# A change to a kernel

A Trainium2 kernel in raw Bass. Each change is traced through the code before it is run; then its result is given, and at the end why.

## The inputs

From the reference program:

~~~python
D_MODEL = 2048
BATCH = 1
SEQ = 512
DEPTH = 1
HEAD_DIM = D_MODEL // 16
N_HEADS_MOBA = 6
N_HEADS_FOX = 6
N_HEADS_MEM = 4
W_MOBA = N_HEADS_MOBA * HEAD_DIM
W_FOX = N_HEADS_FOX * HEAD_DIM
W_MEM = N_HEADS_MEM * HEAD_DIM
MIX_WIDTH = W_MOBA + W_FOX + W_MEM
IN_WIDTH = 4 * W_MOBA + 4 * W_FOX + N_HEADS_FOX + 2 * W_MEM
N_MEM = 256
MOBA_BLOCK = 256
MOBA_TOPK = 3
MOBA_Q_CHUNK = 16
FOX_Q_BLOCK = 128
T5_BUCKETS = 32
T5_MAX_DIST = 128
EPS = 1e-6
NEG = -1e30
kernel_name = "hybrid_moba_fox_memory_parallel_heads"
_drawn_inputs = setup_inputs
def setup_inputs(seed: int = 0) -> dict:
    key = jax.random.key(seed)
    ks = jax.random.split(key, 11)
    f32 = jnp.float32
    x = jax.random.normal(ks[0], (BATCH, SEQ, D_MODEL), f32)
    mem = jax.random.normal(ks[1], (BATCH, N_MEM, D_MODEL), f32)
    w_in = jax.random.normal(ks[2], (DEPTH, D_MODEL, IN_WIDTH), f32) * D_MODEL ** -0.5
    b_forget = 2.0 + 0.5 * jax.random.normal(ks[3], (DEPTH, N_HEADS_FOX), f32)
    w_mem_kv = jax.random.normal(ks[4], (DEPTH, D_MODEL, 2 * W_MEM), f32) * D_MODEL ** -0.5
    w_out = jax.random.normal(ks[5], (DEPTH, MIX_WIDTH, D_MODEL), f32) * MIX_WIDTH ** -0.5
    g_pre = 1.0 + 0.1 * jax.random.normal(ks[6], (DEPTH, D_MODEL), f32)
    g_post = 1.0 + 0.1 * jax.random.normal(ks[7], (DEPTH, D_MODEL), f32)
    g_mem = 1.0 + 0.1 * jax.random.normal(ks[8], (DEPTH, D_MODEL), f32)
    rel_bias = 0.5 * jax.random.normal(ks[9], (N_HEADS_MOBA, T5_BUCKETS), f32)
    return {"x": x, "mem": mem, "w_in": w_in, "b_forget": b_forget, "w_mem_kv": w_mem_kv,
            "w_out": w_out, "g_pre": g_pre, "g_post": g_post, "g_mem": g_mem,
            "rel_bias": rel_bias}
def setup_inputs(seed=0):
    import zlib
    import numpy as np
    out = dict(_drawn_inputs(seed))
    spreads = {}
    factors = {'g_mem': 2.897}
    for name, (base, spread) in spreads.items():
        noise = np.random.default_rng([zlib.crc32(name.encode()), seed]).standard_normal(out[name].shape)
        drawn = base * np.exp(spread * noise) if base else spread * noise
        out[name] = jnp.asarray(drawn.astype(out[name].dtype))
    for name, factor in factors.items():
        out[name] = (out[name] * factor).astype(out[name].dtype)
    return out
~~~

## The kernel

This version passes the check below. Parts that the changes do not touch are left out, as marked.

~~~python
import math
from contextlib import ExitStack
import numpy as np
import concourse.bass as bass
from concourse import mybir
F32 = mybir.dt.float32
F32R = mybir.dt.float32r
BF16 = mybir.dt.bfloat16
ALU = mybir.AluOpType
ACTF = mybir.ActivationFunctionType
AX_X = mybir.AxisListType.X
P = 128
D = 2048
S = 512
# ... lines 15 to 17 left out
QB = S // P
NMEM = 256
MB = NMEM // P
# ... lines 21 to 35 left out
RAW = 6
RING = 3
OUT_RING = 5
SUMS = 3
# ... lines 40 to 42 left out
PRODUCTS = 7
OPERANDS = MEM_PIECES + PRODUCTS * PAIRS
PIECES = MEM_PIECES + 4 * PAIRS
OCH = D // 512
OUT_GROUPS = OCH // 2
SUBS = KH // 2
TILES = MB + QB
LAST_TILE = NAB - 1 - KH
TOK_A, TOK_B, TOK_C, TOK_D, TOK_E, TOK_F, TOK_G = range(7)
R11, R21, R22, R12 = range(4)
WHOLE = {TOK_A: 0, TOK_D: 1, TOK_F: 2}
LATE = {TOK_B: 0, TOK_C: 1, TOK_E: 2, TOK_G: 3}
Y_PART = {TOK_A: (0, 0), TOK_B: (0, 0), TOK_D: (1, 0), TOK_E: (0, 1), TOK_F: (1, 1), TOK_G: (1, 0)}
Y_ORDER = [TOK_A, TOK_D, TOK_B, TOK_C, TOK_E, TOK_G, TOK_F]
LATE_ORDER = [TOK_B, TOK_C, TOK_E, TOK_G]
PIECE_OF = {TOK_A: R11, TOK_D: R12, TOK_G: R22}
SUM_OF = {TOK_B: 0, TOK_C: 1, TOK_E: 2, TOK_F: 3}
SUM_USER = [TOK_B, TOK_C, TOK_E, TOK_F]
DRAM_SUM = {TOK_B: ((1, 0), (1, 1)), TOK_C: (None, (0, 0)), TOK_E: ((0, 0), (1, 0)), TOK_F: (None, (0, 1))}
CHAINED = {TOK_C: TOK_B, TOK_F: TOK_C}
SUM_QUARTERS = [(g, i, j) for i in (TOK_B, TOK_E, TOK_C, TOK_F) for g in (0, 1) for j in range(4)]
# ... lines 64 to 70 stand in the diff
SERIES = [1.0 / (2 * k + 1) for k in range(8, 0, -1)]
LOW_AT = [P * i * (i + 1) // 2 for i in range(QB - 1)]
MASK_PARTS = QB + QB - 2
def quarters_of(p):
    return [n for n in range(len(SUM_QUARTERS)) if 2 + 3 * n // 4 == p]
def operand(p, i):
    return MEM_PIECES + PRODUCTS * p + i
def piece(p, j):
    return MEM_PIECES + 4 * p + j
OUT_PRODUCTS = [(0, TOK_A), (0, TOK_D), (1, TOK_A)] + [
    (g, i) for g in range(OUT_GROUPS) for i in (TOK_B, TOK_C, TOK_E, TOK_F) + ((TOK_D,) if g else ()) + (TOK_G,)]
STEPS = [(g, i, j) for g, i in OUT_PRODUCTS for j in ((0, 2, 3, 1) if (g, i) == (0, TOK_D) else range(SUBS))]
STEP_OF = {step: n for n, step in enumerate(STEPS)}
OUT_PART = {TOK_A: (0, 0), TOK_D: (0, 1), TOK_G: (1, 1)}
LAST_STEPS = len(STEPS) - SUBS
X_AFTER = (LAST_STEPS - 5, LAST_STEPS - 1)
FINISH_DURING = {LAST_STEPS - SUBS + 1: (0, 2), LAST_STEPS - SUBS + 2: (1, 3)}
def out_operand(step):
    return OPERANDS + STEP_OF[step]
def out_piece(step):
    return PIECES + STEP_OF[step]
# ... lines 92 to 128 left out
def build(nc, x, mem, w_in, b_forget, w_mem_kv, w_out, g_pre, g_post, g_mem, rel_bias, buckets, out):
    ctx = ExitStack()
    with ctx:
# ... lines 132 to 140 left out
        raw, raw_at = place("raw", [P, RAW, PW], F32)
        ring, ring_at = place("ring", [P, RING, 2, PW], F32R)
        sums, ws_at = place("sums", [P, SUMS, PW], F32)
# ... lines 144 to 165 left out
        stat, _ = place("stat", [P, 6, 8], F32)
# ... lines 167 to 170 left out
        stage, _ = place("stage", [P, 4, D], F32, at=ws_at)
# ... lines 172 to 199 left out
        def token_f32(i):
            return parts_f32[:, LATE[i], :, 1] if i in LATE else whole_f32[:, WHOLE[i], :, 1]
# ... lines 202 to 236 left out
        raw_landed = [sem(f"raw_landed{i}") for i in range(RAW)]
# ... lines 238 to 257 left out
        lo_done = sem("lo_done")
        sum_done = sem("sum_done")
        used = sem("used")
        mem_free = sem("mem_free")
        squares_done = sem("squares_done")
        root_done = sem("root_done")
        stat_step = sem("stat_step")
        tile_scaled = sem("tile_scaled")
        bank_turned = sem("bank_turned")
# ... lines 267 to 270 left out
        whole_ready = sem("whole_ready")
        parts_made = sem("parts_made")
        late_f32 = sem("late_f32")
        late_hi = sem("late_hi")
        late_ready = sem("late_ready")
# ... lines 276 to 347 left out
        def raw_tile(m):
            return raw[:, m % RAW]
        def sum_tile(p, s):
            return sums[:, (4 * p + s) % SUMS]
# ... lines 352 to 388 left out
        last_head = ABHead(NAB - 1)
        @block.sync
        def _(sp):
            def load_tile(t):
                if t == 4:
                    sp.wait_ge(bank_turned, 8)
                    sp.wait_ge(squares_done, 1)
                if t == 5:
                    sp.wait_ge(mem_squared, 1)
                sp.dma_start(stage[:, t % 4], token_tile(t)).then_inc(stage_landed[t - MB], 16)
            def load_memory(half):
                cols = slice(D // 2 * half, D // 2 * (half + 1))
                for i in range(MB):
                    sp.dma_start(stage[:, i, cols], token_tile(i)[:, cols]).then_inc(mem_landed[i][half], 16)
            def load(m, src):
                before = m - RAW
                if before >= PIECES:
                    sp.wait_ge(lo_done, out_operand(STEPS[before - PIECES]) + 1)
                elif before >= MEM_PIECES:
                    p, j = divmod(before - MEM_PIECES, 4)
                    if j == R22:
# ... lines 410 to 415 stand in the diff
                             ).then_inc(raw_landed[m % RAW], 16)
            for t in range(STRIPS_MEM):
                for half in range(2):
                    if t == 0:
                        load_memory(half)
                    load(2 * t + half, w_kv_v[:, KH * half:KH * (half + 1), P * t:P * (t + 1)])
                    if 2 * t + half in LOAD_AFTER:
                        load_tile(LOAD_AFTER[2 * t + half])
                if t == 4:
                    sp.dma_start(relT[0:BUCKETS], rel_bias.rearrange("h b -> b h"),
                                 allow_slow_non_contiguous=True).then_inc(rel_landed, 16)
                    sp.dma_start(hot[:], buckets).then_inc(rel_landed, 16)
                    sp.dma_start(bfor[:], b_forget.rearrange("a h -> h a"),
                                 allow_slow_non_contiguous=True).then_inc(forget_landed, 16)
                    sp.dma_start(wf_raw[:], w_in_v[:, :, COL_F:COL_F + NB]).then_inc(forget_landed, 16)
            def store_y(head):
                sp.wait_ge(y_raw, head.hh + 1)
                sp.dma_start(y_dram[P * head.y_tile:P * (head.y_tile + 1), :], ybuf[:]).then_inc(y_stored, 16)
            def load_bias(head):
                a = head.a
                if a > 0:
                    sp.wait_ge(negmax_ready, head.scores)
# ... lines 438 to 441 left out
                sp.dma_start(bias[:], src).then_inc(bias_landed, 16)
            def copy_quarter(n):
                g, i, j = SUM_QUARTERS[n]
                if n > 1:
                    sp.wait_ge(sum_added, 16 * (n - 1))
                src = sum_dram[g, CHAINED[i]] if i in CHAINED else w_out_block(g, *DRAM_SUM[i][0])
                sp.dma_start(rows_of(sum_dram[g, i], j), rows_of(src, j)).then_inc(sum_copied[n % 2], 16)
            for p in range(PAIRS):
                one, two = columns(p)
                pieces = [(one, 0), (two, 0), (two, 1), (one, 1)]
                def load_two(first):
                    for j in (first, first + 1):
                        col, half = pieces[j]
                        load(piece(p, j), w_in_v[:, KH * half:KH * (half + 1), col:col + P])
# ... lines 456 to 460 left out
                if p == NM + 1:
                    sp.wait_ge(f_scan, 1)
                    sp.dma_start(negc_dram, fbuf[:, 1, :]).then_inc(negc_stored, 16)
                    sp.wait_ge(negc_stored, 16)
# ... lines 465 to 469 left out
                if p == 0:
                    sp.wait_ge(table_copied, 2)
                    sp.dma_start(table_dram, table[:]).then_inc(table_stored, 16)
                if p == 1:
                    sp.wait_ge(table_stored, 16)
                    sp.dma_start(toep_dram.rearrange("(h p) s -> h p s", h=NA),
                                 bass.AP(table_dram.tensor, P - 1, [[TABLE, NA], [-1, P], [1, S]])
                                 ).then_inc(toep_stored, 16)
                if p == NM:
                    sp.wait_ge(toep_stored, 16)
            store_y(ABHead(NAB - 2))
            def load_steps(first, end):
                for n in range(first, end):
                    g, i, j = STEPS[n]
                    if i in SUM_OF and j == 0:
                        sp.wait_ge(sum_added, 16 * (SUM_QUARTERS.index((g, i, SUBS - 1)) + 1))
                    load(PIECES + n, rows_of(out_block(g, i), j).rearrange("(e p) n -> p e n", p=P))
            def load_y(i):
                k, t = Y_PART[i]
                sp.wait_ge(used, operand(last_pair, i) + 1)
                for e0, e1 in ((0, LAST_TILE), (LAST_TILE + 1, KH)) if k else ((0, KH),):
                    sp.dma_start(token_f32(i)[:, e0:e1], y_dram_v[:, KH * k + e0:KH * k + e1, T2 * t:T2 * (t + 1)]
                                 ).then_inc(y_landed[i], 16)
            sp.wait_ge(y_stored, 16 * (NH - 1))
            load_steps(0, 2)
            load_y(TOK_A)
# ... lines 496 to 505 left out
            def load_x(s):
                sp.dma_start(xres[s][:], x[0, P * s:P * (s + 1), :]).then_inc(xres_landed[s], 16)
            sp.wait_ge(used, product_end(1, TOK_B))
# ... lines 509 to 511 left out
            sp.wait_ge(used, product_end(1, TOK_C))
# ... lines 513 to 515 left out
            for n, s in enumerate((2, 3, 0, 1)):
                for j in range(OCH):
                    sp.wait_ge(final_done, OCH * n + j + 1)
                    sp.dma_start(out[0, P * s:P * (s + 1), S * j:S * (j + 1)], result_tile(s, j)
                                 ).then_inc(out_stored, 16)
            sp.wait_ge(out_stored, 16 * OCH * QB)
        @block.tensor
        def _(pe):
# ... lines 524 to 529 left out
            def strip(t, between):
                if t >= 3:
                    pe.wait_ge(mem_free, t - 2 if t < 5 else t - 1)
                for half in range(2):
                    pe.wait_ge(lo_done, 2 * t + half + 1)
# ... lines 535 to 544 left out
            def product(p, i):
                bank = {TOK_B: e_ps, TOK_F: e_ps, TOK_D: c_ps}.get(i, d_ps[p % 2])
                if i == TOK_A and p >= 2:
# ... lines 548 to 552 left out
                if i == TOK_C:
# ... lines 554 to 562 left out
                w = weights(operand(p, i))
                hi, lo = token_operand(i)
                both = both_parts(i)
                if packed(p):
                    pe.wait_ge(hi_done, operand(p, i) + 1)
                    for k in range(KH):
                        pe.matmul(bank[:], w[:, 0, k], both[:, k], start=i in (TOK_A, TOK_B) and k == 0, stop=False,
                                  skip_group_check=True)
                pe.wait_ge(lo_done, operand(p, i) + 1)
                for k in range(KH):
# ... lines 573 to 575 left out
                    else:
                        last = three(bank[:, 0:T2], (w[:, 0, k], w[:, 1, k]), (hi[:, k], lo[:, k]),
                                     i in (TOK_A, TOK_B) and k == 0, k == KH - 1)
                last.then_inc(used, 1)
            def turn_tiles(pair, half):
                for b in range(4 * half, 4 * half + 4):
                    n = 8 * pair + b
                    if b % 4 == 0:
                        for i in range(2):
                            if pair == 0:
                                pe.wait_ge(mem_landed[i][half], 16)
                            else:
                                pe.wait_ge(tile_scaled, 2 * (pair - 1) + i + 1)
# ... lines 589 to 592 left out
                    for j in range(2):
                        kt = 2 * b + j
                        for i in range(2):
                            last = pe.transpose(turn_ps(pair, b)[:, 2 * P * j + P * i:2 * P * j + P * (i + 1)],
                                                stage[:, (2 * pair + i) % 4, P * kt:P * (kt + 1)], ident[:])
                    last.then_inc(bank_turned, 1)
# ... lines 599 to 711 left out
            pe.wait_ge(whole_ready, 2)
# ... lines 713 to 719 left out
            forget_gates(0, TOK_A, slice(0, T2), first=True)
            forget_gates(1, TOK_D, slice(0, T2))
            pe.wait_ge(whole_ready, 3)
# ... lines 723 to 760 left out
            def out_passes(g, i, j, b, bank):
# ... lines 762 to 764 left out
                for e in range(2):
                    k = 2 * j + e
                    last = three(bank[b][:], (hi[:, k, cols], lo[:, k, cols]), (w[:, 0, e], w[:, 1, e]),
                                 i in (TOK_A, TOK_B) and k == 0, k == KH - 1)
                return last
            def before_block(g, i, b):
# ... lines 771 to 773 left out
                if i == TOK_A and g == 0:
# ... lines 775 to 777 left out
                if i == TOK_A and g == 1:
# ... lines 779 to 782 left out
                if i in (TOK_D, TOK_C):
# ... lines 784 to 790 left out
            for n, (g, i, j) in enumerate(STEPS):
                bank = {TOK_D: out_c, TOK_B: out_e, TOK_F: out_e}.get(i, out_d[g])
                if n == LAST_STEPS:
                    for b in range(2):
                        before_block(g, i, b)
                        for k in range(SUBS):
                            if b == 0:
                                pe.wait_ge(lo_done, out_operand((g, i, k)) + 1)
# ... lines 799 to 802 left out
                if n == 1:
                    for b in range(2):
                        before_block(g, i, b)
                        for k in range(2):
                            if b == 0:
                                pe.wait_ge(lo_done, out_operand((g, i, k)) + 1)
# ... lines 809 to 817 left out
                pe.wait_ge(lo_done, out_operand((g, i, j)) + 1)
# ... lines 819 to 844 left out
        def _(act):
            def hi(n, dst, src):
                act.activation(dst, src, ACTF.Copy).then_inc(hi_done, 1)
            def hi_mem(n):
                act.wait_ge(raw_landed[n % RAW], 16 * (n // RAW + 1))
                if n >= RING:
                    act.wait_ge(used, n - RING + 1)
                hi(n, ring[:, n % RING, 0], raw_tile(n))
            def hi_operand(p, i):
                n = operand(p, i)
                if i in SUM_OF:
                    act.wait_ge(sum_done, 4 * p + SUM_OF[i] + 1)
                    src = sum_tile(p, SUM_OF[i])
                else:
                    m = piece(p, PIECE_OF[i])
                    act.wait_ge(raw_landed[m % RAW], 16 * (m // RAW + 1))
                    src = raw_tile(m)
                act.wait_ge(used, n - RING + 1)
                hi(n, ring[:, n % RING, 0], src)
            def hi_out(step):
# ... lines 865 to 867 left out
                act.wait_ge(raw_landed[m % RAW], 16 * (m // RAW + 1))
# ... lines 869 to 871 left out
                elif at < OUT_RING:
                    act.wait_ge(lo_done, operand(last_pair, TOK_F) + 1)
                else:
                    act.wait_ge(used, n - OUT_RING + 1)
                hi(n, out_slot(step)[:, 0], raw_tile(m))
            def squares(t):
                if t >= MB:
                    act.wait_ge(stage_landed[t - MB], 16)
                    act.wait_ge(squares_done, t - 1)
                act.activation(waste[:], stage[:, t % 4], ACTF.Square, accum_out=sq[:, t:t + 1]
                               ).then_inc(squares_done, 1)
            def root(count, col, n=1, source=squares_done):
                act.wait_ge(source, count)
                act.activation(stat[:, 1, col:col + n], sq[:, col:col + n], ACTF.Sqrt, scale=1.0 / D, bias=eps[:]
                               ).then_inc(root_done, 1)
            def hi_memory(b0, b1):
                for b in range(b0, b1):
                    act.wait_ge(bank_turned, b + 1)
# ... lines 890 to 894 left out
            def take_tokens(pair, half):
                dst = token_f32({(1, 0): TOK_B, (1, 1): TOK_G, (2, 0): TOK_E, (2, 1): TOK_F}[pair, half])
                for b in range(4 * half, 4 * half + 4):
                    act.wait_ge(bank_turned, 8 * pair + b + 1)
# ... lines 899 to 906 left out
                i, sign = {(1, 0): (TOK_A, -1.0), (1, 1): (TOK_D, 1.0), (2, 1): (TOK_F, 1.0)}[pair, half]
                act.activation(tok[:, WHOLE[i], :, 0], dst, ACTF.Copy, scale=sign).then_inc(whole_hi, 1)
            def hi_late(i):
                if i == TOK_B:
                    act.wait_ge(used, MEM_PIECES)
                    act.wait_ge(parts_made, 1)
                if i in (TOK_C, TOK_E):
                    act.wait_ge(parts_made, 5)
                if i == TOK_G:
                    act.wait_ge(late_f32, 1)
                act.activation(late[:, LATE[i], :, 0], token_f32(i), ACTF.Copy).then_inc(late_hi, 1)
            def take_product(p, i):
                if i in (TOK_A, TOK_B, TOK_C):
                    act.wait_ge(used, operand(p, i) + 1)
                cols = slice(0, S if packed(p) else T2)
                parts = slice(0, 2 if packed(p) else 1)
                if i == TOK_A:
# ... lines 924 to 930 left out
                if i == TOK_C:
# ... lines 932 to 941 left out
            def low_half(p, i):
                act.wait_ge(used, operand(p, i) + 1)
# ... lines 944 to 949 left out
            def first_strip(p, i):
# ... lines 951 to 956 left out
                else:
                    act.wait_ge(used, operand(p, i) + 1)
# ... lines 959 to 962 left out
            def second_strip(p, i):
# ... lines 964 to 968 left out
                else:
                    if packed(p):
                        act.wait_ge(merged, merge_count(p, TOK_G))
                    else:
                        act.wait_ge(used, operand(p, i) + 1)
# ... lines 974 to 1022 left out
            act.activation(stat[:, 1, 0:1], eps[:], ACTF.Sqrt)
            act.wait_ge(gain_copied, 1)
            hi_memory(0, 2)
            hi_mem(0)
            hi_memory(2, 6)
            hi_mem(1)
            hi_memory(6, 8)
            def hi_keys(m):
                act.wait_ge(mem_free, m + 1)
                act.activation(kmv[:, 2 * m], k_mem[:], ACTF.Copy).then_inc(k_hi, 1)
            hi_mem(2)
            hi_mem(3)
            for half in range(2):
                act.wait_ge(mem_landed[0][half], 16)
            squares(0)
            hi_mem(4)
            hi_mem(5)
            act.wait_ge(mem_squared, 1)
            root(1, 0, MB)
            squares(2)
            root(2, 2)
            hi_mem(6)
            squares(3)
            root(3, 3)
# ... lines 1047 to 1052 stand in the diff
            hi_keys(2)
# ... lines 1054 to 1060 stand in the diff
            hi_mem(12)
            hi_mem(13)
            for i, (bank, lo_, hi_) in enumerate(table_banks):
                act.wait_ge(table_made, i + 1)
                act.activation(table[:, lo_:hi_], bank[0:NA, 0:hi_ - lo_], ACTF.Copy).then_inc(table_copied, 1)
            take_tokens(2, 0)
            hi_mem(14)
            act.wait_ge(forget_landed, 32)
            act.wait_ge(wf_cleared, 2)
            act.activation(wf[:, 0, :, 0:NB], wf_raw[:, 0:KH], ACTF.Copy, scale=-1.0)
            act.activation(wf[:, 1, :, 0:NB], wf_raw[:, KH:KT], ACTF.Copy)
            act.activation(wf[:, 2, :, 0:NB], wf_raw[:, 0:KH], ACTF.Copy)
            act.activation(wf[:, 3, :, 0:NB], wf_sum[:], ACTF.Copy).then_inc(wf_hi, 1)
            hi_mem(15)
            hi_v_mem(0)
            take_tokens(2, 1)
            hi_v_mem(1)
            hi_operand(0, 0)
            hi_v_mem(2)
            hi_late(TOK_B)
            hi_operand(0, 1)
            hi_v_mem(3)
            hi_late(TOK_C)
# ... lines 1084 to 1092 left out
            def after_operand(p, i):
                if i == TOK_E and p >= NM:
                    second_strip(p, TOK_E)
                if p == 0 and i == TOK_A:
# ... lines 1097 to 1139 left out
            def hi_y(i, e0=0, e1=KH):
                k, _ = Y_PART.get(i, (0, 0))
                dst = token_operand(i)[0]
                act.activation(dst[:, e0:e1], token_f32(i)[:, e0:e1], ACTF.Copy, scale=-1.0 if i == TOK_A else 1.0
                               ).then_inc(y_split, 1)
            for p in range(PAIRS):
                for i in range(PRODUCTS):
# ... lines 1147 to 1152 left out
                    if p == last_pair and i == TOK_E:
                        act.wait_ge(y_landed[TOK_A], 16)
                        hi_y(TOK_A)
# ... lines 1156 to 1171 left out
            def out_taken(g, i):
                if i == TOK_A:
# ... lines 1174 to 1188 left out
                if i == TOK_C:
# ... lines 1190 to 1197 left out
            def y_work(n):
# ... lines 1199 to 1212 left out
                if n == 10:
                    act.wait_ge(y_sum, 2)
                    hi_y(TOK_C)
# ... lines 1216 to 1223 left out
            for n, (g, i, j) in enumerate(STEPS):
                if n >= LAST_STEPS:
                    continue
                if n % SUBS == SUBS - 1 and i in (TOK_A, TOK_B, TOK_C):
# ... lines 1228 to 1231 left out
                    out_taken(g, i)
                y_work(n)
                if n in FINISH_DURING:
                    m, s = FINISH_DURING[n]
                    root(m + 1, s, source=ssq_done)
            for b in range(2):
                square(1, TOK_G, b)
                root(3 + b, b, source=ssq_done)
        @block.vector
        def _(dve):
            steps = [0]
            def chain(ins):
                steps[0] += 1
                ins.then_inc(stat_step, 1)
                dve.wait_ge(stat_step, steps[0])
            def minus(dst, a_, hi_):
                return dve.tensor_tensor(dst, a_, hi_.bitcast(F32), ALU.subtract)
            def lo_mem(n):
                dve.wait_ge(hi_done, n + 1)
                minus(ring[:, n % RING, 1], raw_tile(n), ring[:, n % RING, 0]).then_inc(lo_done, 1)
            def add_weights(p, i):
# ... lines 1253 to 1258 stand in the diff
                before = 4 * p + s - SUMS
                if before >= 0:
                    dve.wait_ge(lo_done, operand(before // 4, SUM_USER[before % 4]) + 1)
# ... lines 1262 to 1268 stand in the diff
                            1: (sum_tile(p, 0), raw_tile(piece(p, R11))),
                            2: (raw_tile(piece(p, R11)), raw_tile(piece(p, R21))),
                            3: (sum_tile(p, 1), raw_tile(piece(p, R12)))}[s]
                dve.tensor_tensor(sum_tile(p, s), one, two, ALU.add).then_inc(sum_done, 1)
            def lo_operand(p, i):
                n = operand(p, i)
                dve.wait_ge(hi_done, n + 1)
                src = sum_tile(p, SUM_OF[i]) if i in SUM_OF else raw_tile(piece(p, PIECE_OF[i]))
                minus(ring[:, n % RING, 1], src, ring[:, n % RING, 0]).then_inc(lo_done, 1)
            def lo_out(step):
                dve.wait_ge(hi_done, out_operand(step) + 1)
                slot = out_slot(step)
                minus(slot[:, 1], raw_tile(out_piece(step)), slot[:, 0]).then_inc(lo_done, 1)
            def rstd(count, col, meanwhile=lambda: None, n=1):
                c = slice(col, col + n)
                dve.tensor_scalar(stat[:, 0, c], sq[:, c], 1.0 / D, EPS, ALU.mult, ALU.add)
                meanwhile()
                dve.wait_ge(root_done, count)
                chain(dve.reciprocal(stat[:, 2, c], stat[:, 1, c]))
                if n == 1:
                    chain(dve.scalar_tensor_tensor(out=stat[:, 3, c], in0=stat[:, 2, c], scalar=stat[:, 2, c],
                                                   in1=stat[:, 0, c], op0=ALU.mult, op1=ALU.mult))
                else:
                    chain(dve.tensor_tensor(stat[:, 3, c], stat[:, 2, c], stat[:, 2, c], ALU.mult))
# ... lines 1293 to 1304 stand in the diff
                    for j in range(2):
                        kt = 2 * b + j
                        last = dve.scalar_tensor_tensor(
                            out=mem_tile(1, kt), in0=turn_ps(0, b)[:, T2 * j:T2 * (j + 1)],
                            scalar=gains[:, 0, kt:kt + 1], in1=mem_tile(0, kt).bitcast(F32),
                            op0=ALU.mult, op1=ALU.subtract)
                    last.then_inc(bank_taken, 1)
            def lo_whole(i):
                dve.wait_ge(whole_hi, WHOLE[i] + 1)
                if i == TOK_F:
                    dve.wait_ge(parts_made, 5)
                high, low = tok[:, WHOLE[i], :, 0], tok[:, WHOLE[i], :, 1]
                if i == TOK_A:
                    last = dve.scalar_tensor_tensor(out=low, in0=token_f32(TOK_B), scalar=-1.0, in1=high.bitcast(F32),
                                                    op0=ALU.mult, op1=ALU.subtract)
                else:
                    last = minus(low, token_f32(TOK_G if i == TOK_D else TOK_F), high)
                last.then_inc(whole_ready, 1)
            def difference_b():
                dve.wait_ge(bank_f32, TURNS - 4)
                dve.wait_ge(whole_ready, 1)
                dve.tensor_tensor(token_f32(TOK_B), token_f32(TOK_B), token_f32(TOK_E), ALU.subtract
                                  ).then_inc(parts_made, 1)
            def parts_c_e(half):
                dve.wait_ge(bank_f32, TURNS - 2 + 2 * half)
                dve.wait_ge(parts_made, 1)
                k = slice(SUBS * half, SUBS * (half + 1))
                f, b, c, e = (token_f32(i)[:, k] for i in (TOK_F, TOK_B, TOK_C, TOK_E))
                dve.tensor_tensor(c, f, b, ALU.add).then_inc(parts_made, 1)
                dve.tensor_tensor(e, e, f, ALU.subtract).then_inc(parts_made, 1)
            def lo_late(i):
                dve.wait_ge(late_hi, LATE_ORDER.index(i) + 1)
                minus(late[:, LATE[i], :, 1], token_f32(i), late[:, LATE[i], :, 0]).then_inc(late_ready, 1)
            def gated(head):
                dve.wait_ge(pv_done, head.hh + 1)
                dve.wait_ge(gate_ready, 2 * (head.hh + 1))
                if head.hh > 0:
                    dve.wait_ge(y_stored, 16 * head.hh)
                bank = pt_ps[0]
                dve.scalar_tensor_tensor(out=ybuf[:], in0=bank[:], scalar=0.5, in1=gate[:], op0=ALU.mult,
                                         op1=ALU.mult).then_inc(y_raw, 1)
            def take_product(p, i):
                parts = slice(0, 2 if packed(p) else 1)
                if i == TOK_C:
                    dve.wait_ge(six_taken, p + 1)
                    dve.wait_ge(five_taken, p + 1)
                    dve.tensor_tensor(halves(e_ps)[:, parts], halves(e_ps)[:, parts], one_six[:, parts], ALU.subtract
                                      ).then_inc(e_less_six, 1)
                if i == TOK_E:
                    dve.wait_ge(used, operand(p, i) + 1)
                    last = dve.tensor_tensor(five[:, parts], halves(d_ps[p % 2])[:, parts], five[:, parts], ALU.add)
                    if packed(p):
                        last.then_inc(five_added, 1)
                        dve.wait_ge(five_added, p - NM + 1)
                        last = dve.tensor_tensor(five[:, 0], five[:, 0], five[:, 1], ALU.add)
                    last.then_inc(last_two_ready, 1)
            def merge(p, i):
# ... lines 1362 to 1370 left out
                dve.tensor_tensor(dst, high, low, ALU.add).then_inc(merged, 1)
            def first_strip(p, i):
# ... lines 1373 to 1378 left out
                dve.scalar_tensor_tensor(out=q[:, 1, cols], in0=bank[:, 0:T2], scalar=SCALE, in1=q[:, 0, cols].bitcast(F32),
                                         op0=ALU.mult, op1=ALU.subtract).then_inc(q_ready, 1)
            def second_strip(p, i):
# ... lines 1382 to 1394 left out
                dve.scalar_tensor_tensor(out=gate[:, cols], in0=gate[:, cols], scalar=1.0, in1=src, op0=ALU.add,
                                         op1=ALU.mult).then_inc(gate_ready, 1)
            def copy_v_mem(t):
# ... lines 1398 to 1400 left out
                dve.tensor_tensor(vT[:, 0:NMEM], mem_strip(t), rstd_mem[:], ALU.mult).then_inc(mem_free, 1)
# ... lines 1402 to 1406 left out
            def row_max(head, i):
                dve.wait_ge(scores_done, head.scores + i + 1)
                if head.memory:
                    two = slice(2 * i, 2 * i + 2)
                    dve.tensor_reduce(rowmax[:, two], score_ps[i][:].rearrange("p (a n) -> p a n", a=2), AX_X,
                                      ALU.max).then_inc(max_done, 1)
                    dve.wait_ge(max_done, 2 * head.m + i + 1)
                    dve.tensor_scalar(negmax[:, two], rowmax[:, two], -1.0, None, ALU.mult).then_inc(negmax_ready, 1)
# ... lines 1415 to 1425 left out
                dve.tensor_tensor_reduce(prob[:, i % 2, 0:n], score_ps[i % 2][:, 0:n], b, -1.0, BIG, ALU.add,
                                         ALU.min, negmax[:, i:i + 1]).then_inc(negmax_ready, 1)
            def invert(head, pair):
                dve.wait_ge(exp_done, head.scores + (pair + 1 if head.memory else 2 * pair + 2))
                two = slice(2 * pair, 2 * pair + 2)
                dve.reciprocal(rinv[:, two], rowsum[:, two]).then_inc(rinv_ready, 1)
# ... lines 1432 to 1445 left out
            def take_keys(m):
                dve.wait_ge(used, 2 * m + 2)
                if m > 0:
                    dve.wait_ge(k_taken, m)
                dve.tensor_tensor(k_mem[:], mem_strip(m), rstd_mem[:], ALU.mult).then_inc(mem_free, 1)
            def lo_keys(m):
                dve.wait_ge(k_hi, m + 1)
                minus(kmv[:, 2 * m + 1], k_mem[:], kmv[:, 2 * m]).then_inc(k_taken, 1)
            lo_mem(2)
            lo_mem(3)
            for half in range(2):
                dve.wait_ge(mem_landed[1][half], 16)
            dve.tensor_tensor_reduce(waste_mem[:], stage[:, 1], stage[:, 1], 1.0, 0.0, ALU.mult, ALU.add,
                                     sq[:, 1:2]).then_inc(mem_squared, 1)
            lo_mem(4)
            dve.wait_ge(mem_squared, 1)
            dve.wait_ge(squares_done, 1)
            rstd(1, 0, lambda: lo_mem(5), MB)
            for i in range(MB):
                dve.tensor_scalar(rstd_diag[:, i], ident[:], stat[:, 4, i:i + 1], None, ALU.mult).then_inc(diag_ready, 1)
            dve.wait_ge(rstd_spread, 1)
# ... lines 1467 to 1475 stand in the diff
            lo_keys(1)
            take_keys(2)
# ... lines 1478 to 1487 stand in the diff
            copy_v_mem(NM)
            lo_mem(12)
            lo_mem(13)
            lo_whole(TOK_D)
            copy_v_mem(NM + 1)
            lo_mem(14)
            difference_b()
            dve.wait_ge(wf_hi, 1)
            dve.wait_ge(wf_cleared, 2)
            dve.scalar_tensor_tensor(out=wf[:, 0, :, 32:32 + NB], in0=wf_raw[:, 0:KH], scalar=-1.0,
                                     in1=wf[:, 0, :, 0:NB].bitcast(F32), op0=ALU.mult, op1=ALU.subtract)
            minus(wf[:, 1, :, 32:32 + NB], wf_raw[:, KH:KT], wf[:, 1, :, 0:NB])
            minus(wf[:, 2, :, 32:32 + NB], wf_raw[:, 0:KH], wf[:, 2, :, 0:NB])
            minus(wf[:, 3, :, 32:32 + NB], wf_sum[:], wf[:, 3, :, 0:NB]).then_inc(wf_ready, 1)
            lo_mem(15)
            lo_v_mem(0)
            parts_c_e(0)
            copy_v_mem(NM + 2)
            parts_c_e(1)
            lo_whole(TOK_F)
# ... lines 1508 to 1521 stand in the diff
                z, e, s2, p = fbuf[:, 0], fbuf[:, 1], fbuf[:, 2], fbuf[:, 3]
                last = len(SERIES) + 3
                if n > last:
                    return
                dve.wait_ge(f_series, n + 1)
                if n == 0:
                    dve.tensor_tensor(e, e, p, ALU.mult).then_inc(f_series, 1)
                elif n == 1:
                    dve.tensor_tensor(s2, e, e, ALU.mult).then_inc(f_series, 1)
                elif n == 2:
                    dve.tensor_scalar(p, s2, SERIES[0], None, ALU.mult).then_inc(f_series, 1)
                elif n < last - 1:
                    dve.scalar_tensor_tensor(out=p, in0=p, scalar=SERIES[n - 2], in1=s2, op0=ALU.add, op1=ALU.mult
                                             ).then_inc(f_series, 1)
                elif n == last - 1:
                    dve.scalar_tensor_tensor(out=p, in0=p, scalar=1.0, in1=e, op0=ALU.add, op1=ALU.mult
                                             ).then_inc(f_series, 1)
                else:
                    dve.wait_ge(f_pool, 4)
                    dve.tensor_tensor(z, p, z, ALU.subtract).then_inc(f_parts, 1)
# ... lines 1542 to 1552 left out
            def after_operand(p, i):
                if i == TOK_C:
# ... lines 1555 to 1561 left out
                if p == 0 and i == TOK_C:
                    lo_late(TOK_G)
                if p == 0 and i == TOK_E:
                    dve.wait_ge(f_low, 1)
                    dve.scalar_tensor_tensor(out=fbuf[:, 0], in0=f_ps[0:NB, :], scalar=bfor[:, 0:1], in1=fbuf[:, 1],
                                             op0=ALU.add, op1=ALU.add).then_inc(f_z, 1)
# ... lines 1568 to 1572 left out
                if p == NM - 1 and i == TOK_G:
                    dve.wait_ge(f_parts, 1)
                    dve.tensor_tensor_scan(fbuf[:, 1], fbuf[:, 3], fbuf[:, 0], 0.0, ALU.add, ALU.add).then_inc(f_scan, 1)
# ... lines 1576 to 1588 left out
                elif head is not None and p == head.pair_g:
# ... lines 1590 to 1592 left out
                    if i == 4:
                        row_max(head, 2)
                        row_max(head, 3)
                        if p == last_pair:
                            lo_y(TOK_A, 1).then_inc(y_ready, 1)
# ... lines 1598 to 1610 left out
            def lo_y(i, count, e0=0, e1=KH):
                dve.wait_ge(y_split, count)
                hi, lo = token_operand(i)
                whole, low, high = token_f32(i)[:, e0:e1], lo[:, e0:e1], hi[:, e0:e1]
                if i == TOK_A:
                    return dve.scalar_tensor_tensor(out=low, in0=whole, scalar=-1.0, in1=high.bitcast(F32),
                                                    op0=ALU.mult, op1=ALU.subtract)
                return minus(low, whole, high)
            def add_y(i, one, two, op):
                dve.tensor_tensor(token_f32(i), token_f32(one), token_f32(two), op).then_inc(y_sum, 1)
            def last_gated():
# ... lines 1622 to 1624 left out
                for i, cols in ((TOK_D, slice(0, T2)), (TOK_G, slice(0, T2)), (TOK_F, slice(T2, S))):
                    last = dve.scalar_tensor_tensor(out=token_f32(i)[:, LAST_TILE], in0=pt_ps[0][:, cols], scalar=0.5,
                                                    in1=gate[:, cols], op0=ALU.mult, op1=ALU.mult)
                last.then_inc(y_raw, 1)
            def y_work(n):
# ... lines 1630 to 1638 left out
                if n == 6:
                    dve.wait_ge(y_landed[TOK_B], 16)
                    dve.wait_ge(y_landed[TOK_E], 16)
                    add_y(TOK_B, TOK_B, TOK_E, ALU.subtract)
                if n == 8:
# ... lines 1644 to 1646 left out
                    add_y(TOK_C, TOK_B, TOK_F, ALU.add)
# ... lines 1648 to 1650 left out
                if n == 10:
                    dve.wait_ge(y_landed[TOK_G], 32)
                    add_y(TOK_G, TOK_G, TOK_C, ALU.subtract)
                if n == 11:
                    dve.wait_ge(y_sum, 3)
                    lo_y(TOK_C, 6).then_inc(y_ready, 1)
                if n == 12:
                    add_y(TOK_E, TOK_E, TOK_F, ALU.subtract)
# ... lines 1659 to 1664 left out
            def gain(g, i, b):
# ... lines 1666 to 1672 left out
                dve.tensor_tensor(o, src, gpost[:, S * n:S * (n + 1)], ALU.mult).then_inc(o_gained, 1)
            def out_taken(g, i):
                if i == TOK_C:
                    for b in range(2):
                        dve.wait_ge(out_six_taken, 2 * g + b + 1)
                        dve.wait_ge(out_five_taken, 2 * g + b + 1)
                        dve.tensor_tensor(out_e[b][:], out_e[b][:], out_six[:, b], ALU.subtract
                                          ).then_inc(out_less_six, 1)
                if i == TOK_E:
                    for b in range(2):
                        product_done(dve, g, i, b)
                        dve.tensor_tensor(result_tile(2 + b, 2 * g + 1), out_d[g][b][:], out_five[:, b], ALU.add
                                          ).then_inc(out_last, 1)
            for p in range(PAIRS):
                for i in range(PRODUCTS):
                    before_operand(p, i)
                    ahead = PRODUCTS * p + i + RING
                    if ahead + 1 < PRODUCTS * PAIRS:
                        add_weights(*divmod(ahead + 1, PRODUCTS))
# ... lines 1692 to 1696 left out
            def finish(m, s, meanwhile):
                dve.wait_ge(part_done, max(n for n, r in enumerate(results) if r[2] == s) + 1)
                dve.tensor_reduce(sq[:, s:s + 1], part[:, s], AX_X, ALU.add).then_inc(ssq_done, 1)
                dve.wait_ge(ssq_done, m + 1)
                rstd(ROOTS + 1 + m, s, meanwhile)
                dve.wait_ge(xres_landed[s], 16)
                for j in range(OCH):
                    o = result_tile(s, j)
                    dve.wait_ge(o_gained, [r[2:] for r in results].index((s, j)) + 1)
                    dve.scalar_tensor_tensor(out=o, in0=o, scalar=stat[:, 4, s:s + 1], in1=xres[s][:, S * j:S * (j + 1)],
                                             op0=ALU.mult, op1=ALU.add).then_inc(final_done, 1)
# ... lines 1708 to 1720 left out
                    finish(*FINISH_DURING[n], lambda: None)
            gain(1, TOK_D, 0)
            gain(1, TOK_D, 1)
            finish(2, 0, lambda: gain(1, TOK_G, 0))
            finish(3, 1, lambda: gain(1, TOK_G, 1))
        @block.gpsimd
        def _(pool):
            pool.memset(waste[:, 0:S], 0.0).then_inc(pool_consts, 1)
            pool.memset(ident[:], 0.0).then_inc(f_pool, 1)
            pool.memset(eps[:], EPS).then_inc(pool_consts, 1)
            pool.memset(ones[:], 1.0).then_inc(pool_consts, 1)
            pool.memset(mask[:], 0.0).then_inc(f_pool, 1)
            pool.wait_ge(f_pool, 2)
            pool.affine_select(out=ident[:], in_=ident[:], compare_op=ALU.not_equal, fill=1.0, base=0,
                               pattern=[[-1, P]], channel_multiplier=1).then_inc(pool_consts, 1)
            pool.affine_select(out=mask[:], in_=mask[:], compare_op=ALU.is_ge, fill=NEG, base=0,
                               pattern=[[-1, P]], channel_multiplier=1).then_inc(pool_consts, 1)
            steps = [2]
            def chain(ins):
                steps[0] += 1
                ins.then_inc(f_pool, 1)
# ... lines 1742 to 1747 stand in the diff
            pool.tensor_tensor(s2, s2, z, ALU.subtract).then_inc(f_neg, 1)
            chain(pool.tensor_scalar(z, z, 0.0, None, ALU.min))
            pool.wait_ge(f_exp, 1)
            pool.tensor_scalar(p, e, 2.0, None, ALU.add).then_inc(f_den, 1)
            def add_quarter(n):
                g, i, j = SUM_QUARTERS[n]
                pool.wait_ge(sum_copied[n % 2], 16 * (n // 2 + 1))
                if n > 0:
                    pool.wait_ge(sum_added, 16 * n)
                pool.dma_start(rows_of(sum_dram[g, i], j), rows_of(w_out_block(g, *DRAM_SUM[i][1]), j),
                               accum_op=ALU.add).then_inc(sum_added, 16)
            def mask_bias(a):
                pool.wait_ge(bias_landed, 16 * (a + 1))
                pool.tensor_tensor(bias[:, S - P:S], bias[:, S - P:S], mask[:], ALU.add).then_inc(bias_masked, 1)
                for i in range(QB - 1):
                    diagonal = slice(LOW_AT[i] + P * i, LOW_AT[i] + P * (i + 1))
                    pool.tensor_tensor(bias_low[:, diagonal], bias[:, P * i:P * (i + 1)], mask[:], ALU.add
                                       ).then_inc(bias_masked, 1)
                for i in range(1, QB - 1):
                    pool.tensor_copy(bias_low[:, LOW_AT[i]:LOW_AT[i] + P * i], bias[:, 0:P * i]
                                     ).then_inc(bias_masked, 1)
# ... lines 1769 to 1790 left out
~~~

## The check

Each version is built for the chip and then run in the instruction-level simulator with its race detector on. The run must end, and the outputs must be finite and agree with the reference within bounds. A version can fail by a data race, a semaphore race, a deadlock, NaN or inf, wrong values, a read of memory that it has not written, or a refusal by the build. The simulator fills memory that was never written with NaN and refuses most reads of bytes that still belong to an earlier tile. The race detector takes semaphore waits and drains, with what follows from them, as order. Queue order serves between TensorE's matmuls and transposes, except in the row-tile case below; on another engine it does not order a compute instruction's write after an earlier compute instruction's read, whatever the distance. It also counts as data races, when nothing orders them, two engines on one PSUM bank and 32-partition quadrant, reads included; two matmuls from different row tiles of one tiling mode into one bank and quadrant; and two Pool instructions in which different Q7 cores both read or both write the same 16 partitions, the cores being counted from each operand's start partition. A wait on an engine's compute instruction covers its earlier compute instructions. Most reads of SBUF or PSUM bytes last written under another tensor's name are refused, padding included.

## Change 1, to the kernel above

~~~diff
--- before.py
+++ after.py
@@ -64,7 +64,7 @@
 LOAD_AFTER = {5: 2, 6: 3, 7: 4, 9: 5}
 TURN_AFTER = {3: (1, 0), 4: (1, 1), 5: (2, 0)}
 TURNS = 4 * (TILES - MB)
-ROOTS = 4
+ROOTS = 5
 WARM_UP = 12
 KEEP_WARM = 4
 BETWEEN_HALVES = 10
@@ -410,6 +410,8 @@
                         sp.wait_ge(lo_done, operand(p, TOK_G) + 1)
                     else:
                         sp.wait_ge(sum_done, 4 * p + (4 if j == R12 else 3))
+                        if p == 0 and j == R11:
+                            sp.wait_ge(lo_done, operand(0, TOK_A) + 1)
                 elif before >= 0:
                     sp.wait_ge(lo_done, before + 1)
                 sp.dma_start(raw_tile(m).rearrange("p (k n) -> p k n", n=src.shape[-1]), src
@@ -1047,6 +1049,7 @@
             hi_mem(7)
             hi_keys(0)
             squares(4)
+            root(4, 4)
             hi_mem(8)
             hi_keys(1)
             hi_mem(9)
@@ -1054,7 +1057,7 @@
             take_tokens(1, 0)
             hi_mem(10)
             squares(5)
-            root(5, 4, 2)
+            root(5, 5)
             hi_mem(11)
             hi_keys(3)
             take_tokens(1, 1)
@@ -1253,6 +1256,8 @@
                 if i not in SUM_OF:
                     return
                 s = SUM_OF[i]
+                if p == 0 and s < SUMS:
+                    return
                 for j in {0: (R21, R22), 1: (R11,), 2: (R11, R21), 3: (R12,)}[s]:
                     m = piece(p, j)
                     dve.wait_ge(raw_landed[m % RAW], 16 * (m // RAW + 1))
@@ -1262,7 +1267,7 @@
                 if s == 1:
                     dve.wait_ge(sum_done, 4 * p + 1)
                 elif s == 3:
-                    dve.wait_ge(sum_done, 4 * p + 2)
+                    dve.wait_ge(sum_done, 4 * p + (2 if p else SUMS))
                 elif s == 0 and p > 0:
                     dve.wait_ge(sum_done, 4 * p)
                 one, two = {0: (raw_tile(piece(p, R21)), raw_tile(piece(p, R22))),
@@ -1293,12 +1298,11 @@
                     chain(dve.tensor_tensor(stat[:, 3, c], stat[:, 3, c], stat[:, 0, c], ALU.mult))
                 chain(dve.tensor_scalar(stat[:, 3, c], stat[:, 3, c], -0.5, 1.5, ALU.mult, ALU.add))
                 chain(dve.tensor_tensor(stat[:, 4, c], stat[:, 2, c], stat[:, 3, c], ALU.mult))
-            def scale_tiles(root_count, t, n=1):
-                dve.wait_ge(squares_done, t + n - 1)
-                rstd(root_count, t, n=n)
-                for i in range(t, t + n):
-                    one = stage[:, i % 4]
-                    dve.tensor_scalar(one, one, stat[:, 4, i:i + 1], None, ALU.mult).then_inc(tile_scaled, 1)
+            def scale_tile(t):
+                dve.wait_ge(squares_done, t)
+                rstd(t, t)
+                one = stage[:, t % 4]
+                dve.tensor_scalar(one, one, stat[:, 4, t:t + 1], None, ALU.mult).then_inc(tile_scaled, 1)
             def lo_memory(b0, b1):
                 for b in range(b0, b1):
                     dve.wait_ge(bank_hi, b + 1)
@@ -1467,9 +1471,9 @@
             chain(dve.tensor_copy(rstd_mem[:], c_ps[:, 0:NMEM]))
             take_keys(0)
             lo_mem(6)
-            scale_tiles(2, 2)
+            scale_tile(2)
             lo_mem(7)
-            scale_tiles(3, 3)
+            scale_tile(3)
             lo_keys(0)
             take_keys(1)
             lo_mem(8)
@@ -1478,10 +1482,11 @@
             lo_mem(9)
             lo_keys(2)
             take_keys(3)
+            scale_tile(4)
             lo_mem(10)
             lo_whole(TOK_A)
             lo_mem(11)
-            scale_tiles(4, 4, 2)
+            scale_tile(5)
             lo_keys(3)
             dve.wait_ge(forget_landed, 32)
             dve.tensor_tensor(wf_sum[:], wf_raw[:, 0:KH], wf_raw[:, KH:KT], ALU.add).then_inc(wf_cleared, 1)
@@ -1508,14 +1513,10 @@
             lo_v_mem(1)
             copy_v_mem(NM + 3)
             lo_operand(0, 0)
-            add_weights(0, 1)
             lo_v_mem(2)
             lo_late(TOK_B)
             lo_operand(0, 1)
             lo_v_mem(3)
-            add_weights(0, 2)
-            dve.wait_ge(parts_made, 5)
-            dve.tensor_tensor(token_f32(TOK_G), token_f32(TOK_G), token_f32(TOK_C), ALU.subtract).then_inc(late_f32, 1)
             lo_operand(0, 2)
             lo_late(TOK_C)
             def forget_series(n):
@@ -1742,6 +1743,20 @@
                 pool.wait_ge(f_pool, steps[0])
             pool.wait_ge(bank_turned, 16)
             pool.memset(wf[:].bitcast(F32), 0.0).then_inc(wf_cleared, 1)
+            def add_first(s, one, two):
+                pool.tensor_tensor(sum_tile(0, s), one, two, ALU.add).then_inc(sum_done, 1)
+            pool.wait_ge(bank_turned, 4 * TILES)
+            for j in (R11, R21, R22):
+                m = piece(0, j)
+                pool.wait_ge(raw_landed[m % RAW], 16 * (m // RAW + 1))
+            add_first(0, raw_tile(piece(0, R21)), raw_tile(piece(0, R22)))
+            pool.wait_ge(sum_done, 1)
+            add_first(1, sum_tile(0, 0), raw_tile(piece(0, R11)))
+            pool.wait_ge(parts_made, 5)
+            pool.wait_ge(whole_ready, 2)
+            pool.tensor_tensor(token_f32(TOK_G), token_f32(TOK_G), token_f32(TOK_C), ALU.subtract).then_inc(late_f32, 1)
+            pool.wait_ge(sum_done, 2)
+            add_first(2, raw_tile(piece(0, R11)), raw_tile(piece(0, R21)))
             z, e, s2, p = fbuf[:, 0], fbuf[:, 1], fbuf[:, 2], fbuf[:, 3]
             pool.wait_ge(f_z, 1)
             chain(pool.tensor_scalar(s2, z, 0.0, 2.0, ALU.min, ALU.mult))
~~~

### Trace

1. The hunks, in order.
- `ROOTS` 4 to 5; it feeds the `root_done` counts in `finish`.
- `load`: one extra `lo_done` wait before reusing the raw slot of piece(0, R11).
- ACT: `root(4, 4)` after `squares(4)`, and `root(5, 5)` in place of `root(5, 4, 2)`.
- `add_weights`: returns early for p = 0, s = 0, 1, 2; s = 3 at p = 0 waits `sum_done` 3 instead of 2.
- `scale_tiles(root_count, t, n=1)` becomes `scale_tile(t)`: `stage`, `stat`, `tile_scaled`.
- DVE: `scale_tile(2)`, `(3)`, `(4)` after `take_keys(3)`, and `(5)`.
- DVE loses `add_weights(0, 1)`, `add_weights(0, 2)`, a `parts_made` wait and the TOK_G subtraction.
- Pool gains three sums for pair 0 and that subtraction, touching `raw`, `sums`, the late tokens, `sum_done` and `late_f32`.

2. Root counts. ACT now issues root(1,0,MB), (2,2), (3,3), (4,4), (5,5), so `root_done` reaches 5 after the last. `squares` increments for t = 0, 2, 3, 4, 5, so `squares_done` is 4 after tile 4 and 5 after tile 5. `root(4, 4)` waits 4 and `root(5, 5)` waits 5. DVE `rstd(t, t)` waits `root_done` 2, 3, 4, 5. In `finish`, `ROOTS + 1 + m` is 6 to 9, matching the four final roots. The counts agree.

3. Does `scale_tile(4)` deadlock in its earlier place? It needs `root(4, 4)`, which ACT issues before `hi_mem(8)`. `squares(4)` needs tile 4, loaded after raw 7 under `bank_turned` 8 and `squares_done` 1. By then DVE has issued up to `take_keys(3)`, and nothing in that chain asks for a later DVE instruction. No cycle.

4. Scaling hazards. The scale of stage slot 0 follows `squares_done` 4, so both the DMA write and the ACT read precede it. Tile 5, slot 1, follows `squares_done` 5. `tile_scaled` still rises in order 2, 3, 4, 5, and PE waits 2(pair-1)+i+1 = 1 to 4. In the n == 1 form each statistic is chained through `stat_step`; the unchained `stat[:, 0, c]` is an earlier instruction covered by the reciprocal's wait. This closes.

5. Pool sums over `stage`. `sums` and `stage` both start at `ws_at`. With PW = 8·128 = 1024, `sums` covers 12 KiB, that is stage slot 0 and half of slot 1. Their last readers are the pair-2 transposes. Pool waits `bank_turned` 4·TILES = 24, and 3 pairs × 8 banks = 24. Those turns follow the scaling, which follows the squares. The bytes are free.

6. Raw pieces. `hi_mem` ends at 15, so MEM_PIECES = 16. R11, R21, R22 are m = 16, 17, 18 in slots 4, 5, 0, with waits of 48, 48 and 64. They match the waits that `add_weights` made. Sum 0 is R21+R22, sum 1 is sum 0+R11 after `sum_done` 1, sum 2 is R11+R21. These are the same operands as in the DVE table. All are SBUF fp32 on 128 partitions, so GpSimd may take them. Each core keeps its own 16 partitions.

7. Can a raw slot be overwritten early? m = 22 replaces m = 16: SP waits `sum_done` 3, and now `lo_done` operand(0, TOK_A)+1 = 17. The old `sum_done` 3 came from DVE after `lo_operand(0, 0)`; the Pool one does not, and the new wait supplies that. `hi_done` precedes that `lo_done`, so ACT's read is covered too. m = 23 replaces R21, read only by sums 0 and 2: `sum_done` 3 suffices. m = 24 replaces R22: SP already holds `sum_done` 3 and waits TOK_G's `lo_done`. m = 25 replaces R12 under `sum_done` 4, made by DVE as before.

8. Is `sum_done` now raced by two engines? Pool gives 1, 2, 3. The DVE's s = 3 sum waits 3 before giving 4, so each value has one meaning. That sum writes slot 3 % 3 = 0, last read by Pool's sum 1 (covered by `sum_done` 3) and by hi/lo of TOK_B (covered by `lo_done` of TOK_B). It reads slot 1, also covered. Pair 1's s = 0 waits `sum_done` 4. ACT's TOK_B, C and E operands wait 1, 2, 3.

9. Pool's `G -= C`. `parts_made` reaches 1 + 4 = 5 once both halves of C exist. `whole_ready` 2 means `lo_whole(TOK_D)` has read G, itself after `whole_hi`, which follows ACT's writes and Copy of G. So Pool's read and write of G are ordered after earlier users. `hi_late(TOK_G)` waits `late_f32`, and the later `lo_late(TOK_G)` waits its `late_hi`.

10. Does DVE overwrite C while Pool still reads it? `lo_late(TOK_C)` writes `late[:, LATE[TOK_C], :, 1]`, apparently the bytes of `token_f32(TOK_C)`; the declaration of `parts_f32` is left out. Its `late_hi` 2 comes from `hi_late(TOK_C)`, which waits only `parts_made` 5. That wait does not cover Pool's subtraction.

11. The other route is `lo_operand(0, 2)`, just before it, which waits `hi_done` 19. `hi_operand(0, 2)` itself needs `sum_done` 2, given before the subtraction, and `used` 16. Its place on ACT lies in the left-out lines after `hi_late(TOK_C)`. In the earlier version the same read and write were both on DVE, where queue order does not serve for a write after a read; the only increments between were `late_f32` and `lo_done` 19. For that order to exist, ACT must have met `late_f32` before `hi_operand(0, 2)`, for instance through `hi_late(TOK_G)`. Such an order covers Pool's read as well, since `late_f32` now comes from Pool. The deciding line is unseen; printed facts favour safety and leave this the main risk.

12. Removed DVE waits. `parts_made` 5 was already met in `lo_whole(TOK_F)`. The raw-landed waits mattered only to the moved sums; `lo_operand` relies on `hi_done`, whose ACT side waits `sum_done` or `raw_landed`.

13. Does Pool block anyone? `sum_done` 1 needs 24 turns. ACT reaches `hi_operand(0, 1)` only after `take_tokens(2, 1)`, which already needs them. `late_f32` needs `parts_c_e(1)` and `lo_whole(TOK_D)`, both issued by DVE before `lo_operand(0, 0)`. Pool's next wait, `f_z`, comes later in DVE order. No cycle.

14. Weighing. Root counts, slot reuse, the shared `sum_done` and the stage alias all close on printed waits. The riskiest new access is Pool's read of `token_f32(TOK_C)` against `lo_late(TOK_C)`; its likely closer is `late_f32` reaching DVE through `hi_done` 19. The forecast is a pass, with a data race as the alternative.

Verdict before the run: it passes the check (chance of passing: 77 in 100).

### Result

The version failed with a data race.

~~~text
RaceCondition: Single-core race (core 0)
WRITE(late_50) without proper synchronization with prior op READ(parts_f32_82) which is Pool instruction #16, but this WRITE is only synchronized with Pool instructions through #15.
Prior Instruction I-11137 :  PL TensorTensor wait:S[whole_ready]>=2 out=[dt.float32@parts_f32_82_set+12544:[[16384, 128], [512, 8], [1, 256]]] in=[dt.float32@parts_f32_82_set+12544:[[16384, 128], [512, 8], [1, 256]], dt.float32@parts_f32_82_set+4352:[[16384, 128], [512, 8], [1, 256]]] op=AluOpType.subtract  update:S[late_f32]++1
Current Instruction I-8983 : DVE TensorTensor wait:S[late_hi]>=2 out=[dt.float32r@late_50_set+4352:[[16384, 128], [512, 8], [1, 256]]] in=[dt.float32@parts_f32_82_set+4352:[[16384, 128], [512, 8], [1, 256]], dt.float32@late_50_set+4096:[[16384, 128], [512, 8], [1, 256]]] op=AluOpType.subtract  update:S[late_ready]++1
~~~

## Trying a fix

Step 10 found it: Pool #16 reads `parts_f32_82` at +4352, the bytes that DVE's `late_50` write takes after `late_hi` 2; cover ends at #15, the second sum. The repair supplies `late_f32` 1 before `lo_late(TOK_C)`, delaying only that write.

~~~diff
--- before.py
+++ after.py
@@ -1519,4 +1519,5 @@
             lo_v_mem(3)
             lo_operand(0, 2)
+            dve.wait_ge(late_f32, 1)
             lo_late(TOK_C)
             def forget_series(n):
~~~

The DVE now waits for the Pool subtraction itself before it overwrites C. That subtraction needs `parts_made` 5 and `whole_ready` 2, both from earlier DVE instructions, and `lo_operand(0, 2)` already depends on Pool's second sum. No cycle appears. No count or space changes. Later writes follow in DVE order. What remains is a fault elsewhere in the moved sums that this race hid, though their printed waits close. Chance of passing: 90 in 100.

The patched version passed the check.

The pass confirms that a wait on `late_f32` closes the reported race without a deadlock here; the patched version was not run on a chip. It is a cure: the subtraction's own completion now precedes the write. The message does not say which instruction #15 is, so the try's "the second sum" is a reading of the printed `sum_done` 2, not of the number. The try's "delaying only that write" is false: the wait sits in DVE's instruction stream, so later DVE instructions can be held too. That gives up possible overlap with the subtraction; the moved sums stay on Pool.

## Why change 1 failed

By the check, a wait covers an engine's instructions only up to the one that raised the semaphore. Before the change, read and write shared DVE's queue, which does not order them. A chip could be harmed too: the Trainium skill's architecture overview calls unsynchronised access by two engines to the same memory a real hazard. Pool could subtract TOK_C's low part and spoil TOK_G.

The trace in hindsight. The forecast made in the trace was wrong. Step 10 found the exact pair and that `late_hi` 2 "does not cover Pool's subtraction". Step 11 then let it go: "printed facts favour safety". It argued backwards that the earlier version must have held a path through `late_f32` into `hi_done` 19, and carried that path over to Pool. No printed line put it there.

The printed waits pointed the other way: `parts_made` 5 on one route to the write, `sum_done` 2 on the other, both met before the subtraction ends. In the failing version the only printed wait on `late_f32` is in `hi_late(TOK_G)`, and `late_hi` reaches 2 before TOK_G's turn in `LATE_ORDER`.

The passing kernel's subtraction stood on DVE's own queue; its pass did not vouch for a reader on another engine. Step 14 repeated the same inference. The patched version passes with the missing wait written out. The counts in steps 2, 6 and 7 recompute correctly.

To carry over. When a compute instruction's read moves to another engine, find every later write of its bytes, aliases included, and name a printed wait, or an explicit drain with what follows from it, that can be passed only after the completion of the moved instruction, or of a later compute instruction on its engine. An order inferred from the old version's pass does not count.
